# Two-layer block: convolution, feed-forward, window pooling and top-two mixture of experts

A Trainium2 kernel in Tile, and a series of changes to it. Each change is traced through the code, then its result is given.

The kernel runs a gated depthwise convolution, a gated feed-forward layer, windowed pooling and a top-two mixture of eight experts over 256 tokens, then a final norm. Class `Weights` streams weight tiles by `nc.sync.dma_start` into nine `raw` buffers; the Scalar engine copies each unit to `w_hi`, the Vector engine writes the remainder to `w_lo`, and six buffers of each feed three matmuls per product. The expert loop walks 56 `(e, f)` steps: two `project` calls, a `flip` of the previous step's `ht`, and a `down` into `py`, with queued pieces in `side` emitted between matmuls. `second_groups` sits at step (4, 1) and handles experts with more than 128 tokens inside `tc.If`. Tile derives the semaphores from tile reads and writes, and a tag's slot passes to its next tile once the earlier tile's accesses are done.

## The inputs

The reference program's inputs, by name, type and shape:

~~~text
x: float32 [1, 256, 1024]
meta_tokens: float32 [16, 1024]
conv_w_pw1: float32 [1, 1024, 2048]
conv_b_pw1: float32 [1, 2048]
conv_w_dw: float32 [1, 31, 1024]
conv_b_dw: float32 [1, 1024]
conv_ln_g: float32 [1, 1024]
conv_ln_b: float32 [1, 1024]
conv_w_pw2: float32 [1, 1024, 1024]
conv_b_pw2: float32 [1, 1024]
pool_w_group: float32 [1, 4, 256, 256]
pool_scale: float32 [1, 1024]
ffn_w_gate: float32 [1, 1024, 2816]
ffn_w_up: float32 [1, 1024, 2816]
ffn_w_down: float32 [1, 2816, 1024]
moe_w_router: float32 [1, 1024, 8]
moe_w_gate: float32 [1, 8, 1024, 3584]
moe_w_up: float32 [1, 8, 1024, 3584]
moe_w_down: float32 [1, 8, 3584, 1024]
mix_norm_g: float32 [2, 1024]
ffn_norm_g: float32 [2, 1024]
final_norm_g: float32 [1024]
~~~

## The kernel

This version passes the check below.

~~~python
import numpy as np
import concourse.bass as bass
import concourse.tile as tile
from concourse import mybir
F32 = mybir.dt.float32
F32R = mybir.dt.float32r
I32 = mybir.dt.int32
U32 = mybir.dt.uint32
AF = mybir.ActivationFunctionType
OP = mybir.AluOpType
PSUM = bass.MemoryType.PSUM
D = 1024
SEQ = 256
META = 16
T = SEQ + META
KC = D // 128
TAPS = 31
DFF = 2816
FC = DFF // 128
FH = FC // 2
NE = 8
DFE = 3584
FT = DFE // 512
WINDOWS = (2, 4, 8, 16)
RMS_EPS = 1e-6
LN_EPS = 1e-5
RAW, RAW_BUFS = 2048, 9
UNIT, W_BUFS = 1024, 6
PE_TAPS = ((4, 7), (5, TAPS), (6, TAPS), (7, TAPS))
DG = 8
ABOUT = 5
SECOND_AT = (4, 1)
POOL_AFTER = (2, 4, 6, 7)
COLS = {}
_o = 0
for _n, _w in (("b_pw1", 16), ("w_dw", KC * TAPS), ("b_dw", KC), ("ln_g", KC), ("ln_b", KC),
               ("b_pw2", KC), ("mix_g0", KC), ("mix_g1", KC), ("ffn_g0", KC), ("ffn_g1", KC),
               ("pool_scale", KC), ("w_router", KC * NE)):
    COLS[_n] = slice(_o, _o + _w)
    _o += _w
NSMALL = _o
class Weights:
    def __init__(self, nc, raw_pool, hi_pool, lo_pool, tiles):
        self.nc, self.raw_pool, self.hi_pool, self.lo_pool = nc, raw_pool, hi_pool, lo_pool
        self.tiles, self.units = tiles, []
        for i, (_, sizes) in enumerate(tiles):
            s = 0
            for n in sizes:
                self.units.append((i, s, n))
                s += n
        self.raw, self.done, self.ahead = {}, {}, W_BUFS
        self.loaded = self.n_hi = self.n_lo = self.used = self.freed = 0
    def load(self, parts=False):
        if self.loaded == len(self.tiles):
            return
        src, sizes = self.tiles[self.loaded]
        t = self.raw_pool.tile([128, RAW], F32, name="raw")
        s = 0
        for n in sizes if parts else [sum(sizes)]:
            self.nc.sync.dma_start(t[:, s:s + n], src[:, s:s + n])
            s += n
        self.raw[self.loaded] = t
        self.loaded += 1
    def hi(self, upto=None):
        end = min(self.freed + self.ahead, len(self.units))
        while self.n_hi < (end if upto is None else min(end, upto)):
            i, s, n = self.units[self.n_hi]
            hi = self.hi_pool.tile([128, UNIT], F32R, name="w_hi")
            lo = self.lo_pool.tile([128, UNIT], F32R, name="w_lo")
            self.nc.scalar.copy(hi[:, :n], self.raw[i][:, s:s + n])
            self.done[self.n_hi] = (hi[:, :n], lo[:, :n])
            self.n_hi += 1
    def lo(self):
        while self.n_lo < self.n_hi:
            i, s, n = self.units[self.n_lo]
            hi, lo = self.done[self.n_lo]
            self.nc.vector.tensor_sub(lo, self.raw[i][:, s:s + n], hi.bitcast(F32))
            self.n_lo += 1
            if self.n_lo == len(self.units) or self.units[self.n_lo][0] != i:
                del self.raw[i]
                self.load()
    def next(self):
        self.used += 1
        assert self.used <= self.n_lo
        return self.done.pop(self.used - 1)
    def release(self, n=1):
        self.freed += n
        self.hi()
def body(tc, xT, w_pw1, w_pw2, w_gu, w_dn, w_pool, m_gate, m_up, m_down, small, final_g, out):
    from contextlib import ExitStack
    nc = tc.nc
    PE, ACT, DVE, POOL = nc.tensor, nc.scalar, nc.vector, nc.gpsimd
    ctx = ExitStack()
    def pool(stack, name, bufs=1, **kw):
        return stack.enter_context(tc.tile_pool(name=name, bufs=bufs, reuse_waits="tile", **kw))
    ctx.enter_context(tc.manual_schedule())
    consts = pool(ctx, "consts")
    raw_pool = pool(ctx, "raw", RAW_BUFS)
    hi_pool = pool(ctx, "whi", W_BUFS)
    lo_pool = pool(ctx, "wlo", W_BUFS)
    sm = consts.tile([128, NSMALL], F32)
    nc.scalar.dma_start(sm, small)
    def col(name, i):
        return sm[:, COLS[name]][:, i:i + 1]
    hs = ctx.enter_context(ExitStack())
    hp = pool(hs, "hp", side="right")
    dense = ctx.enter_context(ExitStack())
    act = pool(dense, "act", side="right")
    tmp = pool(dense, "tmp", 2, side="right")
    h = hp.tile([128, KC, T], F32, name="h")
    for k in range(0, KC, 2):
        nc.sync.dma_start(h[:, k:k + 2], xT[:, k:k + 2])
    tiles = []
    for j in range(KC):
        tiles.append((w_pw1[j], [1024, 1024]))
    for j in range(KC // 2):
        tiles.append((w_pw2[j], [1024, 1024]))
    for s in range(2):
        for f in range(FH):
            tiles.append((w_gu[s * FH + f], [1024, 1024]))
        for m in range(KC):
            tiles.append((w_dn[s, m], [768, 640]))
            if s == 1 and m in POOL_AFTER:
                tiles.append((w_pool[POOL_AFTER.index(m)], [512]))
    steps = [(e, f) for e in range(NE) for f in range(FT)]
    def moe_tile(w, i):
        e, f = steps[i]
        for p in range(2):
            tiles.append((w[e, f, p], [1024, 1024]))
    for i in range(len(steps)):
        moe_tile(m_gate, i)
        moe_tile(m_up, i)
        if i:
            moe_tile(m_down, i - 1)
    moe_tile(m_down, len(steps) - 1)
    W = Weights(nc, raw_pool, hi_pool, lo_pool, tiles)
    for i in range(RAW_BUFS):
        W.load(parts=i < 2)
    diff = consts.tile([128, SEQ], F32)
    POOL.iota(diff, pattern=[[1, SEQ]], base=0, channel_multiplier=-1,
              allow_small_or_imprecise_dtypes=True)
    diff_m = consts.tile([META, META], F32)
    POOL.iota(diff_m, pattern=[[1, META]], base=META, channel_multiplier=-1,
              allow_small_or_imprecise_dtypes=True)
    slots = consts.tile([128, 128], F32)
    POOL.iota(slots, pattern=[[1, 128]], base=0, channel_multiplier=0,
              allow_small_or_imprecise_dtypes=True)
    mean = consts.tile([128, 128], F32)
    DVE.memset(mean, 1.0 / D)
    avg = consts.tile([128, 128], F32)
    DVE.memset(avg, 1.0 / 128)
    neg_avg = consts.tile([128, 128], F32)
    DVE.memset(neg_avg, -1.0 / 128)
    ones = consts.tile([128, 128], F32)
    DVE.memset(ones, 1.0)
    eps = consts.tile([128, 2], F32)
    DVE.memset(eps[:, 0:1], RMS_EPS)
    DVE.memset(eps[:, 1:2], LN_EPS)
    ident = consts.tile([128, 128], F32)
    DVE.tensor_scalar(ident, diff[:, :128], 0.0, None, op0=OP.is_equal)
    before = consts.tile([128, 128], F32)
    DVE.tensor_scalar(before, diff[:, :128], 0.0, None, op0=OP.is_gt)
    wr = consts.tile([128, KC, NE], F32)
    spare = consts.tile([128, 1], F32)
    def table(func):
        ACT.activation(spare, eps[:, 0:1], func)
    def rsqrt(dst, ms, e, scratch, n, p=128):
        ev = RMS_EPS if e == 0 else LN_EPS
        s = scratch.tile([p, n], F32, name="rs_s", bufs=1)
        ACT.activation(s, ms, AF.Sqrt, bias=eps[:p, e:e + 1])
        r0 = scratch.tile([p, n], F32, name="rs_r", bufs=1)
        DVE.reciprocal(r0, s)
        t1 = scratch.tile([p, n], F32, name="rs_t", bufs=1)
        DVE.scalar_tensor_tensor(t1, r0, -0.5, r0, op0=OP.mult, op1=OP.mult)
        DVE.scalar_tensor_tensor(t1, ms, ev, t1, op0=OP.add, op1=OP.mult)
        DVE.scalar_tensor_tensor(dst, t1, 1.5, r0, op0=OP.add, op1=OP.mult)
    def mm3(ps, w, x, first, last):
        PE.matmul(ps, lhsT=w[0], rhs=x[0], start=first, stop=False)
        PE.matmul(ps, lhsT=w[0], rhs=x[1], start=False, stop=False)
        PE.matmul(ps, lhsT=w[1], rhs=x[0], start=False, stop=last)
    xh = act.tile([128, KC, T], F32R, name="xh")
    xl = act.tile([128, KC, T], F32R, name="xl")
    rstd = act.tile([128, T], F32, name="rstd")
    ssq = act.tile([128, T], F32, name="ssq")
    def split(hi, lo, src):
        ACT.copy(hi, src)
        DVE.tensor_sub(lo, src, hi.bitcast(F32))
    def scaled_hi(k, src, g):
        ACT.activation(xh[:, k], src, AF.Copy, scale=g)
    def scaled_lo(k, src, g):
        DVE.scalar_tensor_tensor(xl[:, k], src, g, xh[:, k].bitcast(F32), op0=OP.mult,
                                 op1=OP.subtract)
    def blocks(w, n):
        return [t.rearrange("p (k m) -> p k m", k=n) for t in w]
    def column(psum, behind, x=(xh, xl)):
        ps = psum.tile([128, T], F32, name="mm")
        wh, wl = blocks(W.next(), KC)
        for k in range(KC):
            mm3(ps, (wh[:, k], wl[:, k]), (x[0][:, k], x[1][:, k]), k == 0, k == KC - 1)
        W.release()
        behind(ps)
        W.lo()
    def square(src, **kw):
        sq = tmp.tile([128, T], F32, name="sq", bufs=3)
        ACT.activation(sq, src, AF.Square, **kw)
        return sq
    def add_square(total, m, src):
        if m == 0:
            ACT.activation(total, src, AF.Square)
        else:
            DVE.tensor_add(total, total, square(src))
    def add_mean(ps, n, x):
        PE.matmul(ps, lhsT=mean, rhs=x, start=(n == 0), stop=(n == KC - 1))
    with ExitStack() as cs:
        cv = pool(cs, "cv", side="right")
        dgs = cs.enter_context(ExitStack())
        dg_pool = pool(dgs, "dg", 4, side="right")
        psum = pool(cs, "cps", 5, space=PSUM)
        pstat = pool(cs, "cst", 1, space=PSUM)
        u = cv.tile([128, KC, TAPS - 1 + T], F32, name="u")
        v = cv.tile([128, KC, T], F32, name="v")
        POOL.memset(u[:, :, :TAPS - 1], 0.0)
        for k in range(KC):
            scaled_hi(k, h[:, k], col("mix_g0", k))
            scaled_lo(k, h[:, k], col("mix_g0", k))
        W.hi(1)
        W.lo()
        for k in range(KC):
            ACT.activation(v[:, k], h[:, k], AF.Square)
        ms = pstat.tile([128, T], F32, name="ms")
        active, done, tap_i = [], [], [0]
        def taps(n):
            for _ in range(n):
                if not active:
                    return
                tap_i[0] += 1
                i = tap_i[0] % min(len(active), 3 if done else 2)
                c, j = active[i]
                w = col("w_dw", c * TAPS + j)
                if j == 0:
                    DVE.tensor_scalar(v[:, c], u[:, c, 0:T], w, col("b_dw", c), op0=OP.mult,
                                      op1=OP.add)
                else:
                    DVE.scalar_tensor_tensor(v[:, c], u[:, c, j:j + T], w, v[:, c], op0=OP.mult,
                                             op1=OP.add)
                if j == TAPS - 1:
                    done.append(c)
                    active.pop(i)
                else:
                    active[i] = (c, j + 1)
        pe_taps = [(c, j) for c, n in PE_TAPS for j in range(n)]
        pe_taps = [pe_taps[i:i + DG] for i in range(0, len(pe_taps), DG)]
        diags = []
        def build_diags():
            if not pe_taps:
                return
            group = pe_taps.pop(0)
            t = dg_pool.tile([128, DG, 128], F32, name="dg")
            for i, (c, j) in enumerate(group):
                ACT.activation(t[:, i], ident, AF.Copy, scale=col("w_dw", c * TAPS + j))
            diags.append((group, t))
        sig = {}
        def glu_gate(c, ps):
            if c == 0:
                W.lo()
                for k in range(KC):
                    add_mean(ms, k, v[:, k])
                rsqrt(rstd, ms, 0, tmp, T)
            a = tmp.tile([128, T], F32, name="hn")
            DVE.tensor_mul(a, ps, rstd)
            sig[c] = tmp.tile([128, T], F32, name="sig")
            ACT.activation(sig[c], a, AF.Sigmoid, bias=col("b_pw1", KC + c))
        def glu(c, ps):
            b = tmp.tile([128, T], F32, name="hn")
            DVE.tensor_mul(b, ps, rstd)
            DVE.scalar_tensor_tensor(u[:, c, TAPS - 1:], b, col("b_pw1", c), sig.pop(c), op0=OP.add,
                                     op1=OP.mult)
        on_pe = dict(PE_TAPS)
        for c in range(KC):
            column(psum, lambda ps: glu_gate(c, ps))
            taps(2)
            column(psum, lambda ps: glu(c, ps))
            if c not in on_pe:
                active.append((c, 0))
            taps(2)
            if c >= 4:
                build_diags()
        mu = pstat.tile([128, T], F32, name="mu")
        msq = pstat.tile([128, T], F32, name="ms")
        z0 = cv.tile([128, T], F32, name="z0")
        z = lambda c: z0 if c == ABOUT else v[:, c]
        cm, n_sum, shifted = [], [0], []
        def shift():
            while cm and done:
                c = done.pop(0)
                DVE.tensor_sub(z(c), v[:, c], cm[0])
                shifted.append((c, square(z(c))))
        def sums():
            while shifted:
                c, sq = shifted.pop(0)
                add_mean(msq, n_sum[0], sq)
                add_mean(mu, n_sum[0], z(c))
                n_sum[0] += 1
        pc = {}
        while diags:
            group, t = diags.pop(0)
            for i, (c, j) in enumerate(group):
                if j == 0:
                    pc[c] = psum.tile([128, T], F32, name="mm")
                end = j == on_pe[c] - 1
                about = end and c > ABOUT
                PE.matmul(pc[c], lhsT=t[:, i], rhs=u[:, c, j:j + T], start=(j == 0),
                          stop=end and not about)
                if end:
                    b = col("b_dw", c)
                    if about:
                        PE.matmul(pc[c], lhsT=neg_avg, rhs=v[:, ABOUT], start=False, stop=True)
                        shifted.append((c, square(pc[c], bias=b)))
                    ACT.activation(v[:, c], pc[c], AF.Identity, bias=b)
                    if on_pe[c] < TAPS:
                        active.append((c, j + 1))
                    elif c == ABOUT:
                        done.append(c)
            if ABOUT in done and not cm:
                cm.append(pstat.tile([128, T], F32, name="cm"))
                PE.matmul(cm[0], lhsT=avg, rhs=v[:, ABOUT], start=True, stop=True)
            build_diags()
            taps(DG)
            shift()
            if len(shifted) > 1:
                sums()
        taps(KC * TAPS)
        shift()
        table(AF.Sqrt)
        sums()
        dgs.close()
        sx = pool(cs, "sx", side="right")
        sh = sx.tile([128, KC, T], F32R, name="sh")
        slo = sx.tile([128, KC, T], F32R, name="slo")
        d2 = tmp.tile([128, T], F32, name="hn")
        ACT.activation(d2, mu, AF.Square)
        var = tmp.tile([128, T], F32, name="sig")
        DVE.tensor_sub(var, msq, d2)
        rsqrt(rstd, var, 1, tmp, T)
        table(AF.Silu)
        dr = cv.tile([128, T], F32, name="dr")
        DVE.tensor_mul(dr, mu, rstd)
        s = None
        for k in range(KC + 1):
            prev = s
            if k < KC:
                n = tmp.tile([128, T], F32, name="hn")
                DVE.tensor_mul(n, z(k), rstd)
                DVE.tensor_sub(n, n, dr)
                s = tmp.tile([128, T], F32, name="sig")
                ACT.activation(s, n, AF.Silu, scale=col("ln_g", k), bias=col("ln_b", k))
            if k:
                split(sh[:, k - 1], slo[:, k - 1], prev)
        def mixed(m, ps):
            DVE.scalar_tensor_tensor(h[:, m], ps, col("b_pw2", m), h[:, m], op0=OP.add, op1=OP.add)
            scaled_hi(m, h[:, m], col("ffn_g0", m))
            scaled_lo(m, h[:, m], col("ffn_g0", m))
            add_square(ssq, m, h[:, m])
        ws = [blocks(W.next(), KC) for _ in range(4)]
        ps4 = [psum.tile([128, T], F32, name="mm") for _ in range(4)]
        for k in range(KC):
            for m in range(4):
                wh, wl = ws[m]
                mm3(ps4[m], (wh[:, k], wl[:, k]), (sh[:, k], slo[:, k]), k == 0, k == KC - 1)
        for m in range(0, 4, 2):
            W.release(2)
            if m == 0:
                W.lo()
            mixed(m, ps4[m])
            mixed(m + 1, ps4[m + 1])
        W.lo()
        for m in range(4, KC):
            column(psum, lambda ps: mixed(m, ps), (sh, slo))
    h3 = h[:, :, META:]
    toks = ((0, META, 128), (1, META + 128, 128), (2, 0, META))
    po = pool(dense, "po", side="right")
    y_t = po.tile([128, 2, D], F32, name="y_t")
    y_m = po.tile([META, D], F32, name="y_m")
    band = po.tile([128, 4, SEQ], F32R, name="band")
    band_m = po.tile([META, 4, META], F32R, name="band_m")
    def make_band(dst, diff, n, scratch):
        c0 = scratch.tile([n[0], n[1]], F32, name="b0", bufs=1)
        eq = scratch.tile([n[0], n[1]], F32, name="b1", bufs=1)
        DVE.tensor_scalar(eq, diff, 0.0, None, op0=OP.is_equal)
        for i, w in enumerate(WINDOWS):
            DVE.tensor_scalar(c0, diff, 0.0, 1.0 / w, op0=OP.is_ge, op1=OP.mult)
            DVE.scalar_tensor_tensor(c0, diff, float(w), c0, op0=OP.is_lt, op1=OP.mult)
            DVE.tensor_sub(dst[:, i], c0, eq)
    with ExitStack() as cs:
        ff = pool(cs, "ff", side="right")
        psum = pool(cs, "fps", 3, space=PSUM)
        pstat = pool(cs, "fst", 1, space=PSUM)
        ppool = pool(cs, "fpt", 2, space=PSUM)
        gh = ff.tile([128, FH, T], F32R, name="gh")
        gl = ff.tile([128, FH, T], F32R, name="gl")
        ms = pstat.tile([128, T], F32, name="ms")
        sl = {}
        def gate(s, f, ps):
            if s == 0 and f == 0:
                PE.matmul(ms, lhsT=mean, rhs=ssq, start=True, stop=True)
                rsqrt(rstd, ms, 0, tmp, T)
            a = tmp.tile([128, T], F32, name="hn")
            DVE.tensor_mul(a, ps, rstd)
            sl[f] = tmp.tile([128, T], F32, name="sig")
            ACT.activation(sl[f], a, AF.Silu)
        def up(f, ps):
            b = tmp.tile([128, T], F32, name="hn")
            DVE.tensor_mul(b, ps, rstd)
            DVE.tensor_mul(b, b, sl.pop(f))
            split(gh[:, f], gl[:, f], b)
        st = pstat.tile([128, 3], F32, name="st")
        def pool_sums():
            for b, t0, n in toks:
                PE.matmul(st[:n, b:b + 1], lhsT=ssq[:, t0:t0 + n], rhs=mean[:, 0:1], start=True,
                          stop=True)
        def pool_products(g):
            wh, wl = blocks(W.next(), 2)
            pt = ppool.tile([128, 2, 256], F32, name="pt")
            pm = ppool.tile([META, 256], F32, name="pm", bufs=1)
            for b, t0, n in toks:
                ps = pm if b == 2 else pt[:, b]
                for c in range(2):
                    k = 2 * g + c
                    x = (xh[:, k, t0:t0 + n], xl[:, k, t0:t0 + n])
                    mm3(ps, x, (wh[:, c], wl[:, c]), c == 0, c == 1)
            W.release()
            d = slice(g * 256, g * 256 + 256)
            ACT.copy(y_t[:, :, d], pt)
            ACT.copy(y_m[:, d], pm)
            W.lo()
        for s in range(2):
            for f in range(FH):
                column(psum, lambda ps: gate(s, f, ps))
                column(psum, lambda ps: up(f, ps))
            if s == 0:
                make_band(band, diff, (128, SEQ), ff)
                make_band(band_m, diff_m, (META, META), ff)
                for k in range(KC):
                    DVE.tensor_scalar(wr[:, k], sm[:, COLS["w_router"]][:, k * NE:(k + 1) * NE],
                                      col("ffn_g1", k), None, op0=OP.mult)
            else:
                table(AF.Sqrt)
            for m in range(KC):
                ps = psum.tile([128, T], F32, name="mm")
                for k0, n in ((0, 6), (6, 5)):
                    wh, wl = blocks(W.next(), n)
                    for k in range(n):
                        mm3(ps, (wh[:, k], wl[:, k]), (gh[:, k0 + k], gl[:, k0 + k]),
                            k0 + k == 0, k0 + k == FH - 1)
                    W.release()
                    if k0 == 0:
                        W.lo()
                DVE.tensor_add(h[:, m], ps, h[:, m])
                if s == 1:
                    g = col("mix_g1", m)
                    scaled_hi(m, h[:, m], g)
                    scaled_lo(m, h[:, m], g)
                    add_square(ssq, m, h[:, m])
                W.lo()
                if s == 1 and m in POOL_AFTER[:-1]:
                    pool_products(POOL_AFTER.index(m))
        pool_products(3)
        pool_sums()
        rst = po.tile([128, 3], F32, name="rst")
        for p, c in ((128, slice(0, 2)), (META, slice(2, 3))):
            rsqrt(rst[:p, c], st[:p, c], 0, ff, c.stop - c.start, p)
    res = pool(ctx, "res")
    xth = res.tile([128, 2, D], F32R, name="xth")
    xtl = res.tile([128, 2, D], F32R, name="xtl")
    rc = res.tile([128, 2, NE, 2], F32, name="rc")
    posm = res.tile([128, 2, NE], F32, name="posm")
    cnt_i = res.tile([128, 1], I32, name="cnt_i")
    rt = pool(ctx, "rt")
    with ExitStack() as cs:
        yp = pool(cs, "yp", side="right")
        psum = pool(cs, "pps", 2, space=PSUM)
        ptr = pool(cs, "ptr", 4, space=PSUM)
        pacc = pool(cs, "pacc", 1, space=PSUM)
        yh, yl = (t.rearrange("p k t -> p (k t)")[:, :2 * D].rearrange("p (b d) -> p b d", b=2)
                  for t in (xh, xl))
        ymh = yp.tile([META, D], F32R, name="ymh")
        yml = yp.tile([META, D], F32R, name="yml")
        lgT = pacc.tile([NE, SEQ], F32, name="lgT")
        tr = {}
        def weigh(d):
            d = slice(d * 512, d * 512 + 512)
            for hi, lo, src, r in ((yh[:, 0, d], yl[:, 0, d], y_t[:, 0, d], rst[:, 0:1]),
                                   (yh[:, 1, d], yl[:, 1, d], y_t[:, 1, d], rst[:, 1:2]),
                                   (ymh[:, d], yml[:, d], y_m[:, d], rst[:META, 2:3])):
                ACT.activation(hi, src, AF.Copy, scale=r)
                DVE.scalar_tensor_tensor(lo, src, r, hi.bitcast(F32), op0=OP.mult, op1=OP.subtract)
        def window(m):
            d = slice(m * 128, m * 128 + 128)
            g = m // 2
            ps = psum.tile([128, SEQ], F32, name="po")
            PE.matmul(ps, lhsT=yh[:, 0, d], rhs=band[:, g], start=True, stop=False)
            PE.matmul(ps, lhsT=yl[:, 0, d], rhs=band[:, g], start=False, stop=False)
            PE.matmul(ps[:, 128:], lhsT=yh[:, 1, d], rhs=band[:, g, :128], start=False, stop=False)
            PE.matmul(ps[:, 128:], lhsT=yl[:, 1, d], rhs=band[:, g, :128], start=False, stop=False)
            PE.matmul(ps[:, :META], lhsT=ymh[:, d], rhs=band_m[:, g], start=False, stop=False)
            PE.matmul(ps[:, :META], lhsT=yml[:, d], rhs=band_m[:, g], start=False, stop=True)
            DVE.scalar_tensor_tensor(h3[:, m], ps, col("pool_scale", m), h3[:, m],
                                     op0=OP.mult, op1=OP.add)
        def to_tokens(m):
            PE.matmul(lgT, lhsT=wr[:, m], rhs=h3[:, m], start=(m == 0), stop=(m == KC - 1))
            for t in range(2):
                if m % 4 == 0:
                    tr[t] = ptr.tile([128, 512], F32, name="tr")
                PE.transpose(tr[t][:, m % 4 * 128:(m % 4 + 1) * 128],
                             h3[:, m, t * 128:(t + 1) * 128], ident)
        def token_split(half):
            s = slice(half * 512, half * 512 + 512)
            for t in range(2):
                split(xth[:, t, s], xtl[:, t, s], tr[t])
        def token_squares(half):
            for t in range(2):
                ACT.activation(tr[t], tr[t], AF.Square, accum_out=sq4[:, half, t:t + 1])
        sq4 = rt.tile([128, 2, 2], F32, name="sq4")
        weigh(0)
        for m in range(KC + 1):
            if m == 2:
                weigh(1)
            if m < KC:
                window(m)
            if m:
                to_tokens(m - 1)
            if m == 4:
                token_split(0)
                token_squares(0)
        lgs = rt.tile([NE, SEQ], F32, name="lgs")
        DVE.tensor_copy(lgs, lgT)
        pl = psum.tile([128, 2, NE], F32, name="po")
        for t in range(2):
            PE.transpose(pl[:, t], lgs[:, t * 128:(t + 1) * 128], ident[:NE, :NE])
        lg = rt.tile([128, 2, NE], F32, name="lg")
        DVE.tensor_copy(lg, pl)
        m8 = rt.tile([128, 2, 8], F32, name="m8")
        ix = rt.tile([128, 2, 8], U32, name="ix")
        ixf = rt.tile([128, 2, 8], F32, name="ixf")
        for t in range(2):
            DVE.max(m8[:, t], lg[:, t])
            DVE.max_index(ix[:, t], m8[:, t], lg[:, t])
        DVE.tensor_copy(ixf, ix)
        oh = rt.tile([128, 2, 2, NE], F32, name="oh")
        sel = rt.tile([128, 2, NE], F32, name="sel")
        for t in range(2):
            for r in range(2):
                DVE.tensor_scalar(oh[:, t, r], slots[:, :NE], ixf[:, t, r:r + 1], None,
                                  op0=OP.is_equal)
        DVE.tensor_add(sel, oh[:, :, 0], oh[:, :, 1])
        pp = psum.tile([128, 3, NE], F32, name="po")
        PE.matmul(pp[:, 0], lhsT=before, rhs=sel[:, 0], start=True, stop=True)
        PE.matmul(pp[:, 1], lhsT=before, rhs=sel[:, 1], start=True, stop=False)
        PE.matmul(pp[:, 1], lhsT=ones, rhs=sel[:, 0], start=False, stop=True)
        PE.matmul(pp[:, 2], lhsT=ones, rhs=sel[:, 0], start=True, stop=False)
        PE.matmul(pp[:, 2], lhsT=ones, rhs=sel[:, 1], start=False, stop=True)
        token_split(1)
        DVE.scalar_tensor_tensor(posm, pp[:, 0:2], 1.0, sel, op0=OP.add, op1=OP.mult)
        DVE.tensor_scalar(posm, posm, -1.0, None, op0=OP.add)
        token_squares(1)
        mst = rt.tile([128, 2], F32, name="mst")
        mxc = rt.tile([128, 1], F32, name="mxc")
        DVE.reduce_max(mxc, pp[:, 2], axis=mybir.AxisListType.X)
        DVE.tensor_copy(cnt_i, mxc)
    def factors_of_tokens():
        DVE.tensor_add(mst, sq4[:, 0], sq4[:, 1])
        DVE.tensor_scalar(mst, mst, 1.0 / D, None, op0=OP.mult)
        rst = rt.tile([128, 2], F32, name="rst3")
        rsqrt(rst, mst, 0, rt, 2)
        dl = rt.tile([128, 2], F32, name="dl")
        DVE.tensor_sub(dl, m8[:, :, 1], m8[:, :, 0])
        DVE.tensor_mul(dl, dl, rst)
        ex = rt.tile([128, 2], F32, name="ex")
        ACT.activation(ex, dl, AF.Exp)
        den = rt.tile([128, 2], F32, name="den")
        DVE.tensor_scalar(den, ex, 1.0, None, op0=OP.add)
        wt = rt.tile([128, 2, 2], F32, name="wt")
        DVE.reciprocal(wt[:, :, 0], den)
        DVE.tensor_mul(wt[:, :, 1], wt[:, :, 0], ex)
        for t in range(2):
            DVE.tensor_scalar(rc[:, t, :, 0], oh[:, t, 0], wt[:, t, 0:1], None, op0=OP.mult)
            DVE.scalar_tensor_tensor(rc[:, t, :, 0], oh[:, t, 1], wt[:, t, 1:2], rc[:, t, :, 0],
                                     op0=OP.mult, op1=OP.add)
            DVE.tensor_copy(rc[:, t, :, 1], rst[:, t:t + 1].to_broadcast([128, NE]))
        table(AF.Silu)
    dense.close()
    hs.close()
    acc = pool(ctx, "acc")
    yacc = acc.tile([128, 2, D], F32, name="yacc")
    grow = acc.tile([128, D], F32, name="grow")
    nc.scalar.dma_start(grow, bass.AP(tensor=final_g.tensor, offset=final_g.offset,
                                      ap=[[0, 128], [1, D]]))
    def assign(P, e, base):
        for t in range(2):
            if base:
                DVE.tensor_scalar(P[:, t], slots, float(base), posm[:, t, e:e + 1], op0=OP.add,
                                  op1=OP.is_equal)
            else:
                DVE.tensor_scalar(P[:, t], slots, posm[:, t, e:e + 1], None, op0=OP.is_equal)
    def gather(e, pm, tiles, base):
        P, xgh, xgl, PT, cr = tiles
        def features(kk):
            ps = pm.tile([128, 512], F32, name="m")
            for k in range(2):
                n = 0
                for x in (xth, xtl):
                    for t in range(2):
                        PE.matmul(ps[:, k * 128:(k + 1) * 128],
                                  lhsT=x[:, t, (kk + k) * 128:(kk + k + 1) * 128], rhs=P[:, t],
                                  start=(n == 0), stop=(n == 3))
                        n += 1
            for k in range(2):
                g = col("ffn_g1", kk + k)
                s = ps[:, k * 128:(k + 1) * 128]
                ACT.activation(xgh[:, kk + k], s, AF.Copy, scale=g)
                DVE.scalar_tensor_tensor(xgl[:, kk + k], s, g, xgh[:, kk + k].bitcast(F32),
                                         op0=OP.mult, op1=OP.subtract)
        def factors():
            ps = pm.tile([128, 512], F32, name="m")
            for t in range(2):
                PE.transpose(ps[:, t * 128:(t + 1) * 128], P[:, t].bitcast(F32), ident)
            for t in range(2):
                PE.matmul(ps[:, 256:258], lhsT=P[:, t].bitcast(F32), rhs=rc[:, t, e],
                          start=(t == 0), stop=(t == 1))
            ACT.copy(PT, ps[:, :256])
            DVE.tensor_copy(cr, ps[:, 256:258])
        return ([lambda: assign(P, e, base)]
                + [lambda kk=kk: features(kk) for kk in range(0, KC, 2)] + [factors])
    def scatter(py, PT, cr, pm, ws):
        yh = ws.tile([128, D], F32R, name="yh", bufs=1)
        yl = ws.tile([128, D], F32R, name="yl", bufs=1)
        def weigh(s):
            ACT.activation(yh[:, s], py[:, s], AF.Copy, scale=cr[:, 0:1])
            DVE.scalar_tensor_tensor(yl[:, s], py[:, s], cr[:, 0:1], yh[:, s].bitcast(F32),
                                     op0=OP.mult, op1=OP.subtract)
        def add(t, s):
            ps = pm.tile([128, 512], F32, name="m")
            PE.matmul(ps, lhsT=PT[:, t * 128:(t + 1) * 128], rhs=yh[:, s], start=True, stop=False)
            PE.matmul(ps, lhsT=PT[:, t * 128:(t + 1) * 128], rhs=yl[:, s], start=False, stop=True)
            DVE.tensor_add(yacc[:, t, s], ps, yacc[:, t, s])
        ss = [slice(0, 512), slice(512, 1024)]
        return ([lambda s=s: weigh(s) for s in ss] + [lambda: None]
                + [lambda t=t, s=s: add(t, s) for t in range(2) for s in ss])
    with ExitStack() as cs:
        ws = pool(cs, "mw", 2)
        pg_pool = pool(cs, "mpg", 2, space=PSUM)
        pu_pool = pool(cs, "mpu", 2, space=PSUM)
        py_pool = pool(cs, "mpy", 1, space=PSUM)
        pm = pool(cs, "mpm", 2, space=PSUM)
        experts, side = {}, []
        def beside():
            W.release()
            if side:
                side.pop(0)()
            W.lo()
        def expert_tiles():
            return (ws.tile([128, 2, 128], F32R, name="P"),
                    ws.tile([128, KC, 128], F32R, name="xgh"),
                    ws.tile([128, KC, 128], F32R, name="xgl"),
                    ws.tile([128, 256], F32R, name="PT"), ws.tile([128, 2], F32, name="cr"))
        def flip_tiles():
            return (ws.tile([128, 512], F32R, name="hh"), ws.tile([128, 512], F32R, name="hl"))
        spares = {}
        def start_expert(e):
            tiles = spares.pop("expert", None) or expert_tiles()
            experts[e] = tiles[1:]
            return gather(e, pm, tiles, 0)
        def project(ps, e, mid=None):
            xgh, xgl = experts[e][:2]
            for k in range(KC):
                if k % 2 == 0:
                    wh, wl = blocks(W.next(), 2)
                if k == 4 and mid:
                    mid()
                PE.matmul(ps, lhsT=xgh[:, k], rhs=wh[:, k % 2], start=(k == 0), stop=False)
                PE.matmul(ps, lhsT=xgl[:, k], rhs=wh[:, k % 2], start=False, stop=False)
                PE.matmul(ps, lhsT=xgh[:, k], rhs=wl[:, k % 2], start=False, stop=(k == KC - 1))
                if k % 2 and k < KC - 1:
                    beside()
        def flip(h_t, tiles=None):
            ps = pm.tile([128, 512], F32, name="m")
            for j in range(4):
                PE.transpose(ps[:, j * 128:(j + 1) * 128], h_t[:, j * 128:(j + 1) * 128], ident)
            hh, hl = tiles or flip_tiles()
            split(hh, hl, ps)
            return hh, hl
        def down(py, hh, hl, f, half_done=None):
            for i in range(8):
                s, j = divmod(i, 4)
                if j % 2 == 0:
                    wh, wl = blocks(W.next(), 2)
                a, b = hh[:, j * 128:(j + 1) * 128], hl[:, j * 128:(j + 1) * 128]
                ps = py[:, s * 512:(s + 1) * 512]
                first, last = f == 0 and j == 0, f == FT - 1 and j == 3
                PE.matmul(ps, lhsT=a, rhs=wh[:, j % 2], start=first, stop=False)
                PE.matmul(ps, lhsT=b, rhs=wh[:, j % 2], start=False, stop=False)
                PE.matmul(ps, lhsT=a, rhs=wl[:, j % 2], start=False, stop=last)
                if j % 2:
                    beside()
                if last and half_done:
                    half_done(s)
        def second_groups():
            count = nc.values_load(cnt_i[0:1, 0:1], min_val=0, max_val=SEQ,
                                   skip_runtime_bounds_check_because="a count of the SEQ tokens")
            tiles, hT = expert_tiles(), flip_tiles()
            spares["expert"] = tiles
            P, *x, PT, cr = tiles
            sl = ws.tile([128, 512], F32, name="sl")
            with tc.If(count > 128), ExitStack() as cs:
                wp = pool(cs, "ow", 1)
                ht = wp.tile([128, 512], F32, name="ht", bufs=1)
                def products(ps, xs, src, first=True, last=True):
                    w = wp.tile([128, 512], F32, name="w", bufs=2)
                    nc.sync.dma_start(w, src)
                    for i, x in enumerate(xs):
                        PE.matmul(ps, lhsT=x.bitcast(F32), rhs=w, start=first and i == 0,
                                  stop=last and i == len(xs) - 1)
                for e in range(NE):
                    for piece in gather(e, pm, tiles, 128):
                        piece()
                    py = py_pool.tile([128, D], F32, name="py")
                    for f in range(FT):
                        pg = pg_pool.tile([128, 512], F32, name="pg")
                        pu = pu_pool.tile([128, 512], F32, name="pu")
                        for src, ps in ((m_gate, pg), (m_up, pu)):
                            for k in range(KC):
                                p, i = divmod(k, KC // 2)
                                products(ps, [t[:, k] for t in x],
                                         src[e, f, p, :, i * 512:(i + 1) * 512], k == 0, k == KC - 1)
                        ACT.activation(sl, pg, AF.Silu, scale=cr[:, 1:2])
                        DVE.scalar_tensor_tensor(ht, pu, cr[:, 1:2], sl, op0=OP.mult, op1=OP.mult)
                        flip(ht, hT)
                        for s in range(2):
                            for j in range(4):
                                products(py[:, s * 512:(s + 1) * 512],
                                         [t[:, j * 128:(j + 1) * 128] for t in hT],
                                         m_down[e, f, s, :, j * 512:(j + 1) * 512],
                                         f == 0 and j == 0, f == FT - 1 and j == 3)
                    for piece in scatter(py, PT, cr, pm, ws):
                        piece()
        pieces = start_expert(0)
        for piece in pieces[:-1]:
            piece()
        factors_of_tokens()
        pieces[-1]()
        for t in range(2):
            side.append(lambda t=t: DVE.tensor_add(yacc[:, t], xth[:, t].bitcast(F32),
                                                   xtl[:, t].bitcast(F32)))
        prev = py = None
        last_T = []
        for e, f in steps:
            if (e, f) == steps[-1]:
                W.ahead = 3
            pg = pg_pool.tile([128, 512], F32, name="pg")
            hT = []
            project(pg, e, (lambda: hT.extend(flip(prev[0]))) if prev else None)
            cr = experts[e][3]
            sl = ws.tile([128, 512], F32, name="sl")
            W.release()
            ACT.activation(sl, pg, AF.Silu, scale=cr[:, 1:2])
            W.lo()
            pu = pu_pool.tile([128, 512], F32, name="pu")
            project(pu, e)
            ht = ws.tile([128, 512], F32, name="ht")
            W.release()
            DVE.scalar_tensor_tensor(ht, pu, cr[:, 1:2], sl, op0=OP.mult, op1=OP.mult)
            W.lo()
            if f == FT - 3 and e + 1 < NE:
                side += start_expert(e + 1)
            if prev:
                pe, pf = prev[1]
                if (e, f) == SECOND_AT:
                    while side:
                        side.pop(0)()
                    second_groups()
                if pf == 0:
                    py = py_pool.tile([128, D], F32, name="py")
                if (e, f) == steps[-1]:
                    table(AF.Sqrt)
                    side += [lambda: None, lambda: None, lambda: last_T.extend(flip(ht))]
                down(py, *hT, pf)
                if pf == FT - 1:
                    side += scatter(py, *experts.pop(pe)[2:], pm, ws)
            prev = (ht, (e, f))
        pieces = scatter(py, *experts.pop(NE - 1)[2:], pm, ws)
        sq = ws.tile([128, 2, 2], F32, name="sq", bufs=1)
        r = ws.tile([128, 2], F32, name="r", bufs=1)
        o = [ws.tile([128, D], F32, name="o", tag="xgh") for _ in range(2)]
        def half_done(s):
            pieces[s]()
            c = slice(s * 512, s * 512 + 512)
            for t in range(2):
                pieces[3 + 2 * t + s]()
                ACT.activation(o[t][:, c], yacc[:, t, c], AF.Square, accum_out=sq[:, s, t:t + 1])
        down(py, *last_T, FT - 1, half_done)
        DVE.tensor_add(sq[:, 0], sq[:, 0], sq[:, 1])
        DVE.tensor_scalar(sq[:, 0], sq[:, 0], 1.0 / D, None, op0=OP.mult)
        rsqrt(r, sq[:, 0], 0, ws, 2)
        for t in range(2):
            for s in range(2):
                c = slice(s * 512, s * 512 + 512)
                DVE.scalar_tensor_tensor(o[t][:, c], yacc[:, t, c], r[:, t:t + 1], grow[:, c],
                                         op0=OP.mult, op1=OP.mult)
                (nc.sync, nc.scalar)[s].dma_start(out[t * 128:(t + 1) * 128, c], o[t][:, c])
    ctx.close()
def layout(i):
    c = np.ascontiguousarray
    chunks = lambda a: c(a.reshape(-1, 128).T)
    x = np.concatenate([i["meta_tokens"], i["x"][0]], axis=0)
    a = {}
    a["xT"] = c(x.reshape(T, KC, 128).transpose(2, 1, 0))
    w = i["conv_w_pw1"][0].reshape(KC, 128, 2, KC, 128)
    a["w_pw1"] = c(w[:, :, ::-1].transpose(3, 1, 2, 0, 4)).reshape(KC, 128, 2048)
    w = i["conv_w_pw2"][0].reshape(KC, 128, KC // 2, 2, 128)
    a["w_pw2"] = c(w.transpose(2, 1, 3, 0, 4)).reshape(KC // 2, 128, 2048)
    w = np.stack([i["ffn_w_gate"][0], i["ffn_w_up"][0]], axis=1).reshape(KC, 128, 2, FC, 128)
    a["w_gu"] = c(w.transpose(3, 1, 2, 0, 4)).reshape(FC, 128, 2048)
    w = i["ffn_w_down"][0].reshape(2, FH, 128, KC, 128)
    a["w_dn"] = c(w.transpose(0, 3, 2, 1, 4)).reshape(2, KC, 128, FH * 128)
    w = i["pool_w_group"][0].reshape(4, 2, 128, 256)
    a["w_pool"] = c(w.transpose(0, 2, 1, 3)).reshape(4, 128, 512)
    for n, s in (("m_gate", "moe_w_gate"), ("m_up", "moe_w_up")):
        w = i[s][0].reshape(NE, 2, KC // 2, 128, FT, 512)
        a[n] = c(w.transpose(0, 4, 1, 3, 2, 5)).reshape(NE, FT, 2, 128, 2048)
    w = i["moe_w_down"][0].reshape(NE, FT, 4, 128, 2, 512)
    a["m_down"] = c(w.transpose(0, 1, 4, 3, 2, 5)).reshape(NE, FT, 2, 128, 2048)
    dw = i["conv_w_dw"][0].reshape(TAPS, KC, 128).transpose(2, 1, 0).reshape(128, KC * TAPS)
    wr = i["moe_w_router"][0].reshape(KC, 128, NE).transpose(1, 0, 2).reshape(128, KC * NE)
    parts = {"b_pw1": chunks(i["conv_b_pw1"][0]), "w_dw": dw, "b_dw": chunks(i["conv_b_dw"][0]),
             "ln_g": chunks(i["conv_ln_g"][0]), "ln_b": chunks(i["conv_ln_b"][0]),
             "b_pw2": chunks(i["conv_b_pw2"][0]), "mix_g0": chunks(i["mix_norm_g"][0]),
             "mix_g1": chunks(i["mix_norm_g"][1]), "ffn_g0": chunks(i["ffn_norm_g"][0]),
             "ffn_g1": chunks(i["ffn_norm_g"][1]), "pool_scale": chunks(i["pool_scale"][0]),
             "w_router": wr}
    a["small"] = c(np.concatenate([parts[n] for n in COLS], axis=1))
    a["final_g"] = c(i["final_norm_g"])
    return a
def kernel(**inputs):
    import concourse.bacc as bacc
    from concourse.bass_utils import run_bass_kernel_spmd
    nc = bacc.Bacc("TRN2", target_bir_lowering=False, num_devices=1)
    arrays = layout({n: np.asarray(v) for n, v in inputs.items()})
    aps = {n: nc.dram_tensor(n, a.shape, mybir.dt.from_np(a.dtype), kind="ExternalInput").ap()
           for n, a in arrays.items()}
    out = nc.dram_tensor("out_0", (SEQ, D), F32, kind="ExternalOutput").ap()
    with tile.TileContext(nc) as tc:
        body(tc, out=out, **aps)
    r = run_bass_kernel_spmd(nc, [arrays], core_ids=[0])
    return r.results[0]["out_0"].reshape(1, SEQ, D)
~~~

## The check

Each version is built for the chip and then run in the instruction-level simulator with its race detector on. The run must end, and the outputs must be finite and agree with the reference within bounds. A version can fail by a data race (a PSUM bank conflict among them), a semaphore race, a deadlock, NaN or inf, wrong values, a read of memory that it has not written, or a refusal by the build. The simulator fills memory that was never written with NaN and refuses most reads of bytes that still belong to an earlier tile. Tile gives a tile its slot at its first write; tiles of one tag take their slots in the order in which the code first writes them, while other ready work may be reordered; a deadlock over slots is found when the kernel is built.

## Change 1, to the kernel above

~~~diff
--- before.py
+++ after.py
@@ -48,7 +48,7 @@
             for n in sizes:
                 self.units.append((i, s, n))
                 s += n
-        self.raw, self.done, self.ahead = {}, {}, W_BUFS
+        self.raw, self.done = {}, {}
         self.loaded = self.n_hi = self.n_lo = self.used = self.freed = 0
     def load(self, parts=False):
         if self.loaded == len(self.tiles):
@@ -62,7 +62,7 @@
         self.raw[self.loaded] = t
         self.loaded += 1
     def hi(self, upto=None):
-        end = min(self.freed + self.ahead, len(self.units))
+        end = min(self.freed + W_BUFS, len(self.units))
         while self.n_hi < (end if upto is None else min(end, upto)):
             i, s, n = self.units[self.n_hi]
             hi = self.hi_pool.tile([128, UNIT], F32R, name="w_hi")
@@ -367,12 +367,9 @@
             for m in range(4):
                 wh, wl = ws[m]
                 mm3(ps4[m], (wh[:, k], wl[:, k]), (sh[:, k], slo[:, k]), k == 0, k == KC - 1)
-        for m in range(0, 4, 2):
-            W.release(2)
-            if m == 0:
-                W.lo()
+        W.release(4)
+        for m in range(4):
             mixed(m, ps4[m])
-            mixed(m + 1, ps4[m + 1])
         W.lo()
         for m in range(4, KC):
             column(psum, lambda ps: mixed(m, ps), (sh, slo))
@@ -602,8 +599,7 @@
                                   op1=OP.is_equal)
             else:
                 DVE.tensor_scalar(P[:, t], slots, posm[:, t, e:e + 1], None, op0=OP.is_equal)
-    def gather(e, pm, tiles, base):
-        P, xgh, xgl, PT, cr = tiles
+    def gather(P, e, pm, xgh, xgl, PT, cr, base):
         def features(kk):
             ps = pm.tile([128, 512], F32, name="m")
             for k in range(2):
@@ -658,18 +654,13 @@
             if side:
                 side.pop(0)()
             W.lo()
-        def expert_tiles():
-            return (ws.tile([128, 2, 128], F32R, name="P"),
-                    ws.tile([128, KC, 128], F32R, name="xgh"),
-                    ws.tile([128, KC, 128], F32R, name="xgl"),
-                    ws.tile([128, 256], F32R, name="PT"), ws.tile([128, 2], F32, name="cr"))
-        def flip_tiles():
-            return (ws.tile([128, 512], F32R, name="hh"), ws.tile([128, 512], F32R, name="hl"))
-        spares = {}
         def start_expert(e):
-            tiles = spares.pop("expert", None) or expert_tiles()
-            experts[e] = tiles[1:]
-            return gather(e, pm, tiles, 0)
+            P = ws.tile([128, 2, 128], F32R, name="P")
+            x = tuple(ws.tile([128, KC, 128], F32R, name=n) for n in ("xgh", "xgl"))
+            PT = ws.tile([128, 256], F32R, name="PT")
+            cr = ws.tile([128, 2], F32, name="cr")
+            experts[e] = (*x, PT, cr)
+            return gather(P, e, pm, *x, PT, cr, 0)
         def project(ps, e, mid=None):
             xgh, xgl = experts[e][:2]
             for k in range(KC):
@@ -682,11 +673,12 @@
                 PE.matmul(ps, lhsT=xgh[:, k], rhs=wl[:, k % 2], start=False, stop=(k == KC - 1))
                 if k % 2 and k < KC - 1:
                     beside()
-        def flip(h_t, tiles=None):
+        def flip(h_t):
             ps = pm.tile([128, 512], F32, name="m")
             for j in range(4):
                 PE.transpose(ps[:, j * 128:(j + 1) * 128], h_t[:, j * 128:(j + 1) * 128], ident)
-            hh, hl = tiles or flip_tiles()
+            hh = ws.tile([128, 512], F32R, name="hh")
+            hl = ws.tile([128, 512], F32R, name="hl")
             split(hh, hl, ps)
             return hh, hl
         def down(py, hh, hl, f, half_done=None):
@@ -707,21 +699,20 @@
         def second_groups():
             count = nc.values_load(cnt_i[0:1, 0:1], min_val=0, max_val=SEQ,
                                    skip_runtime_bounds_check_because="a count of the SEQ tokens")
-            tiles, hT = expert_tiles(), flip_tiles()
-            spares["expert"] = tiles
-            P, *x, PT, cr = tiles
-            sl = ws.tile([128, 512], F32, name="sl")
             with tc.If(count > 128), ExitStack() as cs:
-                wp = pool(cs, "ow", 1)
-                ht = wp.tile([128, 512], F32, name="ht", bufs=1)
+                wp = pool(cs, "ow", 3)
                 def products(ps, xs, src, first=True, last=True):
-                    w = wp.tile([128, 512], F32, name="w", bufs=2)
+                    w = wp.tile([128, 512], F32, name="w")
                     nc.sync.dma_start(w, src)
                     for i, x in enumerate(xs):
                         PE.matmul(ps, lhsT=x.bitcast(F32), rhs=w, start=first and i == 0,
                                   stop=last and i == len(xs) - 1)
                 for e in range(NE):
-                    for piece in gather(e, pm, tiles, 128):
+                    P = ws.tile([128, 2, 128], F32R, name="P")
+                    x = [ws.tile([128, KC, 128], F32R, name=n) for n in ("xgh", "xgl")]
+                    PT = ws.tile([128, 256], F32R, name="PT")
+                    cr = ws.tile([128, 2], F32, name="cr")
+                    for piece in gather(P, e, pm, *x, PT, cr, 128):
                         piece()
                     py = py_pool.tile([128, D], F32, name="py")
                     for f in range(FT):
@@ -732,9 +723,11 @@
                                 p, i = divmod(k, KC // 2)
                                 products(ps, [t[:, k] for t in x],
                                          src[e, f, p, :, i * 512:(i + 1) * 512], k == 0, k == KC - 1)
+                        sl = ws.tile([128, 512], F32, name="sl")
                         ACT.activation(sl, pg, AF.Silu, scale=cr[:, 1:2])
+                        ht = ws.tile([128, 512], F32, name="ht")
                         DVE.scalar_tensor_tensor(ht, pu, cr[:, 1:2], sl, op0=OP.mult, op1=OP.mult)
-                        flip(ht, hT)
+                        hT = flip(ht)
                         for s in range(2):
                             for j in range(4):
                                 products(py[:, s * 512:(s + 1) * 512],
@@ -754,8 +747,6 @@
         prev = py = None
         last_T = []
         for e, f in steps:
-            if (e, f) == steps[-1]:
-                W.ahead = 3
             pg = pg_pool.tile([128, 512], F32, name="pg")
             hT = []
             project(pg, e, (lambda: hT.extend(flip(prev[0]))) if prev else None)
~~~

The change drops `W.ahead`, releases four weight units at once before `mixed`, and has `second_groups` take its working tiles from `ws` inside `tc.If`, with three `w` buffers. Two things are to be checked: whether the `ws` tiles taken inside `tc.If` get slots while `experts[4]` and the pending `hT` stay live, and whether `w_hi` and `w_lo` slots refilled after `W.release(4)` are past their last matmul.

Each pass of `for e in range(NE)` in `second_groups` makes an `xgh`, so eight `xgh` tiles turn over that tag's two slots inside `tc.If`. Expert 4's `P` has had its last reader in `gather`, but `experts[4]` keeps its `xgh` for the `project` calls through step (4, 6). One slot is held and one is free; the block, scheduled as one unit, needs both.

The held slot frees only after those projections. Their `pg` tiles are first written after the block's 56 `pg` tiles, because a tag is first written in code order. The block waits for the projections and they wait for the block. The pending `hT` holds one of two `hh` slots likewise, but the body reaches `xgh` first.

Before `W.release(4)`, 16 columns have released 16 units and `n_hi` is 22, so the six slots hold units 16 to 21. The four new units take the slots of 16 to 19, whose last readers are the `mm3` calls above. That place holds; the build stops at `xgh`.

Verdict: it deadlocks.

Result: the version deadlocked.

~~~text
DeadlockException: Deadlock detected!
Tile xgh_9002 (needed by I-8997, BassTileConditionalBlock from kernel.py::702) is waiting for a slot of tag 'xgh' (without tag= or offset=, a tile's tag is its name) of pool 'mw' (bufs=2); only 1 of that tag's slots is held (by xgh_8315), but this control-flow block can't start until as many are free as its body uses.
If the tiles on a line above must be live at the same time, raise bufs= for their tag or give some of them another tag.
  line 842, in kernel: with tile.TileContext(nc) as tc:
~~~

## Change 2, to the kernel above

~~~diff
--- before.py
+++ after.py
@@ -48,7 +48,7 @@
             for n in sizes:
                 self.units.append((i, s, n))
                 s += n
-        self.raw, self.done, self.ahead = {}, {}, W_BUFS
+        self.raw, self.done = {}, {}
         self.loaded = self.n_hi = self.n_lo = self.used = self.freed = 0
     def load(self, parts=False):
         if self.loaded == len(self.tiles):
@@ -62,7 +62,7 @@
         self.raw[self.loaded] = t
         self.loaded += 1
     def hi(self, upto=None):
-        end = min(self.freed + self.ahead, len(self.units))
+        end = min(self.freed + W_BUFS, len(self.units))
         while self.n_hi < (end if upto is None else min(end, upto)):
             i, s, n = self.units[self.n_hi]
             hi = self.hi_pool.tile([128, UNIT], F32R, name="w_hi")
@@ -367,12 +367,9 @@
             for m in range(4):
                 wh, wl = ws[m]
                 mm3(ps4[m], (wh[:, k], wl[:, k]), (sh[:, k], slo[:, k]), k == 0, k == KC - 1)
-        for m in range(0, 4, 2):
-            W.release(2)
-            if m == 0:
-                W.lo()
+        W.release(4)
+        for m in range(4):
             mixed(m, ps4[m])
-            mixed(m + 1, ps4[m + 1])
         W.lo()
         for m in range(4, KC):
             column(psum, lambda ps: mixed(m, ps), (sh, slo))
@@ -686,7 +683,8 @@
             ps = pm.tile([128, 512], F32, name="m")
             for j in range(4):
                 PE.transpose(ps[:, j * 128:(j + 1) * 128], h_t[:, j * 128:(j + 1) * 128], ident)
-            hh, hl = tiles or flip_tiles()
+            hh = ws.tile([128, 512], F32R, name="hh")
+            hl = ws.tile([128, 512], F32R, name="hl")
             split(hh, hl, ps)
             return hh, hl
         def down(py, hh, hl, f, half_done=None):
@@ -710,12 +708,12 @@
             tiles, hT = expert_tiles(), flip_tiles()
             spares["expert"] = tiles
             P, *x, PT, cr = tiles
-            sl = ws.tile([128, 512], F32, name="sl")
             with tc.If(count > 128), ExitStack() as cs:
                 wp = pool(cs, "ow", 1)
+                sl = wp.tile([128, 512], F32, name="sl", bufs=1)
                 ht = wp.tile([128, 512], F32, name="ht", bufs=1)
                 def products(ps, xs, src, first=True, last=True):
-                    w = wp.tile([128, 512], F32, name="w", bufs=2)
+                    w = wp.tile([128, 512], F32, name="w")
                     nc.sync.dma_start(w, src)
                     for i, x in enumerate(xs):
                         PE.matmul(ps, lhsT=x.bitcast(F32), rhs=w, start=first and i == 0,
@@ -754,8 +752,6 @@
         prev = py = None
         last_T = []
         for e, f in steps:
-            if (e, f) == steps[-1]:
-                W.ahead = 3
             pg = pg_pool.tile([128, 512], F32, name="pg")
             hT = []
             project(pg, e, (lambda: hT.extend(flip(prev[0]))) if prev else None)
~~~

The change drops `W.ahead`, releases four weight units at once, makes `flip` always take new tiles, moves `sl` into `wp` and gives `w` one buffer. Two things are to be checked: whether each `dma_start` into the single `w` slot follows the matmuls that read its previous contents, and whether the `hT` tiles read by `products` in `second_groups` hold what `flip(ht, hT)` produces.

Each `products` call makes one `w` in a pool of one buffer. `nc.sync.dma_start(w, src)` is its first write, and two matmuls, one per entry of `xs`, read it. The next tile gets the slot at its own `dma_start`, once those two matmuls are done. An expert makes 7 × 24 = 168 such loads, and each pair of matmuls needs only its own, so this place holds.

`split` in `flip` writes a fresh pair that `flip(ht, hT)` discards, while `products` reads the pair from `flip_tiles()`, which is unwritten. The build settles slots before execution.

The fresh `hh` tiles number 8 × 7 = 56 inside `tc.If` and turn over both slots of tag `hh`. The block is scheduled as one unit and needs two free. Step (4, 1)'s own `hT` holds one until `down(py, *hT, pf)`. That `down` first writes a `py` made after `second_groups()`, so in code order behind the block's eight `py` tiles. Block and `down` wait for each other.

Verdict: it deadlocks.

Result: the version deadlocked.

~~~text
DeadlockException: Deadlock detected!
Tile hh_9145 (needed by I-9004, BassTileConditionalBlock from kernel.py::711) is waiting for a slot of tag 'hh' (without tag= or offset=, a tile's tag is its name) of pool 'mw' (bufs=2); only 1 of that tag's slots is held (by hh_8899), but this control-flow block can't start until as many are free as its body uses.
If the tiles on a line above must be live at the same time, raise bufs= for their tag or give some of them another tag.
  line 847, in kernel: with tile.TileContext(nc) as tc:
~~~

## Change 3, to the kernel above

~~~diff
--- before.py
+++ after.py
@@ -48,7 +48,7 @@
             for n in sizes:
                 self.units.append((i, s, n))
                 s += n
-        self.raw, self.done, self.ahead = {}, {}, W_BUFS
+        self.raw, self.done = {}, {}
         self.loaded = self.n_hi = self.n_lo = self.used = self.freed = 0
     def load(self, parts=False):
         if self.loaded == len(self.tiles):
@@ -62,7 +62,7 @@
         self.raw[self.loaded] = t
         self.loaded += 1
     def hi(self, upto=None):
-        end = min(self.freed + self.ahead, len(self.units))
+        end = min(self.freed + W_BUFS, len(self.units))
         while self.n_hi < (end if upto is None else min(end, upto)):
             i, s, n = self.units[self.n_hi]
             hi = self.hi_pool.tile([128, UNIT], F32R, name="w_hi")
@@ -367,12 +367,9 @@
             for m in range(4):
                 wh, wl = ws[m]
                 mm3(ps4[m], (wh[:, k], wl[:, k]), (sh[:, k], slo[:, k]), k == 0, k == KC - 1)
-        for m in range(0, 4, 2):
-            W.release(2)
-            if m == 0:
-                W.lo()
+        W.release(4)
+        for m in range(4):
             mixed(m, ps4[m])
-            mixed(m + 1, ps4[m + 1])
         W.lo()
         for m in range(4, KC):
             column(psum, lambda ps: mixed(m, ps), (sh, slo))
@@ -710,12 +707,12 @@
             tiles, hT = expert_tiles(), flip_tiles()
             spares["expert"] = tiles
             P, *x, PT, cr = tiles
-            sl = ws.tile([128, 512], F32, name="sl")
             with tc.If(count > 128), ExitStack() as cs:
                 wp = pool(cs, "ow", 1)
+                sl = wp.tile([128, 512], F32, name="sl", bufs=1)
                 ht = wp.tile([128, 512], F32, name="ht", bufs=1)
                 def products(ps, xs, src, first=True, last=True):
-                    w = wp.tile([128, 512], F32, name="w", bufs=2)
+                    w = wp.tile([128, 512], F32, name="w")
                     nc.sync.dma_start(w, src)
                     for i, x in enumerate(xs):
                         PE.matmul(ps, lhsT=x.bitcast(F32), rhs=w, start=first and i == 0,
@@ -754,8 +751,6 @@
         prev = py = None
         last_T = []
         for e, f in steps:
-            if (e, f) == steps[-1]:
-                W.ahead = 3
             pg = pg_pool.tile([128, 512], F32, name="pg")
             hT = []
             project(pg, e, (lambda: hT.extend(flip(prev[0]))) if prev else None)
@@ -781,8 +776,7 @@
                 if pf == 0:
                     py = py_pool.tile([128, D], F32, name="py")
                 if (e, f) == steps[-1]:
-                    table(AF.Sqrt)
-                    side += [lambda: None, lambda: None, lambda: last_T.extend(flip(ht))]
+                    side.append(lambda: last_T.extend(flip(ht)))
                 down(py, *hT, pf)
                 if pf == FT - 1:
                     side += scatter(py, *experts.pop(pe)[2:], pm, ws)
~~~

The change drops `W.ahead`, releases four weight units at once, moves `sl` into `wp`, gives `w` one buffer, and in the last step queues the final `flip` without the table call and empty entries. Two things are to be checked: whether `last_T` is filled before the final `down` unpacks it, and whether the single `w` slot is reloaded only after the matmuls that read it.

In the last step the lambda `last_T.extend(flip(ht))` enters `side` after `DVE.scalar_tensor_tensor` has written `ht`. Expert 6's seven scatter pieces joined `side` at step (7, 0), and step (7, 1) alone calls `beside` ten times, so `side` is empty. `down(py, *hT, pf)` calls `beside` at `i` = 1, 3, 5 and 7; the first call pops the lambda and puts two tiles in `last_T`. The final `down(py, *last_T, FT - 1, half_done)` comes after the loop. `hT` and `last_T` fill the two `hh` slots. The dropped `table(AF.Sqrt)` wrote only `spare`.

Each `w` is first written by `nc.sync.dma_start(w, src)` and read by two matmuls; the next `w` gets the one slot only when both are done, and the matmuls need no later load. Inside `tc.If` the single `hT` pair is rewritten 56 times, so the block needs one `hh` slot and the enclosing step holds the other. `W.release(4)` follows the `mm3` calls on its four units, and without `W.ahead` `hi` still writes at most `W_BUFS` = 6 units past `freed`, one per slot.

Verdict: it passes the check.

Result: the version passed the check.
